# A change to a kernel

A Trainium2 kernel in Tile. Each change is traced through the code before it is run; then its result is given, and at the end why.

## The inputs

From the reference program:

~~~python
D_MODEL = 1024
BATCH = 1
SEQ = 512
DEPTH = 2
DEC_BATCH = 8
DEC_SEQ = 1
PAST_LEN = 2048
PAGE_SIZE = 128
N_A = DEPTH // 2
N_B = DEPTH - N_A
CONV_EXPAND = 2
D_CONV = CONV_EXPAND * D_MODEL
CONV_WIDTH = 3
N_HEADS = 16
HEAD_DIM = D_MODEL // N_HEADS
KV_HEADS = 4
GROUP = N_HEADS // KV_HEADS
D_ATTN = N_HEADS * HEAD_DIM
N_BRANCH = 3
CMP_STRIDE = 16
CMP_LEN = 2 * CMP_STRIDE
CMP_HIDDEN = HEAD_DIM
SEL_BLOCK = 64
SEL_TOPK = 16
WINDOW = 512
Q_BLOCK = 128
EPS = 1e-6
NEG = -1e30
FORCE = 1e9
SCALE = HEAD_DIM ** -0.5
kernel_name = 'yoco_shortconv_nsa_step'
_drawn_inputs = setup_inputs
def setup_inputs(seed: int = 0) -> dict:
    key = jax.random.key(seed)
    ks = jax.random.split(key, 20)
    n_pages = PAST_LEN // PAGE_SIZE
    n_used = DEC_BATCH * n_pages
    n_pool = n_used + max(1, n_used // 4)
    win_keep = min(WINDOW, PAST_LEN)
    def nrm(k, shape, scale):
        return jax.random.normal(k, shape, jnp.float32) * scale
    page_table = jax.random.permutation(ks[0], n_pool)[:n_used].reshape(DEC_BATCH, n_pages).astype(jnp.int32)
    return {
        'x_prompt': nrm(ks[1], (BATCH, SEQ, D_MODEL), 1.0),
        'x_sample': nrm(ks[2], (DEC_BATCH, DEC_SEQ, D_MODEL), 1.0),
        'cache_conv': nrm(ks[3], (N_A, DEC_BATCH, CONV_WIDTH - 1, D_CONV), 1.0),
        'cache_cmp_kv': nrm(ks[4], (n_pool, PAGE_SIZE, 2, KV_HEADS, HEAD_DIM), 1.0),
        'cache_sel_kv': nrm(ks[5], (n_pool, PAGE_SIZE, 2, KV_HEADS, HEAD_DIM), 1.0),
        'cache_win_kv': nrm(ks[6], (DEC_BATCH, win_keep, 2, KV_HEADS, HEAD_DIM), 1.0),
        'page_table': page_table,
        'norm_a': 1.0 + nrm(ks[7], (N_A, D_MODEL), 0.01),
        'conv_w_in': nrm(ks[8], (N_A, D_MODEL, 4 * D_CONV), D_MODEL ** -0.5),
        'conv_w': nrm(ks[9], (N_A, CONV_WIDTH, D_CONV), CONV_WIDTH ** -0.5),
        'conv_w_out': nrm(ks[10], (N_A, D_CONV, D_MODEL), D_CONV ** -0.5),
        'norm_kv': 1.0 + nrm(ks[11], (D_MODEL,), 0.01),
        'w_kv': nrm(ks[12], (D_MODEL, N_BRANCH * 2 * KV_HEADS * HEAD_DIM), D_MODEL ** -0.5),
        'cmp_pe': nrm(ks[13], (2, CMP_LEN, HEAD_DIM), 0.1),
        'cmp_w1': nrm(ks[14], (2, CMP_LEN * HEAD_DIM, CMP_HIDDEN), (CMP_LEN * HEAD_DIM) ** -0.5),
        'cmp_w2': nrm(ks[15], (2, CMP_HIDDEN, HEAD_DIM), CMP_HIDDEN ** -0.5),
        'norm_b': 1.0 + nrm(ks[16], (N_B, D_MODEL), 0.01),
        'w_qg': nrm(ks[17], (N_B, D_MODEL, 2 * D_ATTN + N_BRANCH * N_HEADS), D_MODEL ** -0.5),
        'w_o': nrm(ks[18], (N_B, D_ATTN, D_MODEL), D_ATTN ** -0.5),
        'norm_f': 1.0 + nrm(ks[19], (D_MODEL,), 0.01),
    }
def setup_inputs(seed=0):
    import zlib
    import numpy as np
    out = dict(_drawn_inputs(seed))
    spreads = {}
    factors = {'cache_cmp_kv': 2.849,
     'cache_sel_kv': 3.748,
     'norm_a': 3.998,
     'norm_kv': 28.914,
     'cmp_pe': 4.085,
     'norm_b': 8.0,
     'norm_f': 32.275}
    for name, (base, spread) in spreads.items():
        noise = np.random.default_rng([zlib.crc32(name.encode()), seed]).standard_normal(out[name].shape)
        drawn = base * np.exp(spread * noise) if base else spread * noise
        out[name] = __import__('jax').numpy.asarray(drawn.astype(out[name].dtype))
    for name, factor in factors.items():
        out[name] = (out[name] * factor).astype(out[name].dtype)
    return out
~~~

## The kernel

This version passes the check below. Parts that the changes do not touch are left out, as marked.

~~~python
from contextlib import ExitStack
import numpy as np
import concourse.bass as bass
import concourse.mybir as mybir
from concourse.masks import make_identity
F32 = mybir.dt.float32
F32R = mybir.dt.float32r
BF16 = mybir.dt.bfloat16
I32 = mybir.dt.int32
AF = mybir.ActivationFunctionType
ALU = mybir.AluOpType
AX = mybir.AxisListType
PSUM = bass.MemoryType.PSUM
DM = 1024
KT = 8
NT = 512
NS = 8
T = NT + NS
HT = T // 2
DC = 2048
EPS = 1e-6
SCALE = 0.125
NEG = -1e30
TOPK = 16
RK = 0.8
NR = 1
WN = 0
RV = 0.4
QORD = (0, 1, 2, 3)
RE = 0.8
FG = 2
SF = 2.0
WE = 13
CA = (1, 3)
TO = (4, 0, 1, 2, 3)
ZP = (0, 1, 2)
YP = (0, 1, 2)
SK = 1
PX = (1, 3, 5)
HV = ()
WL = 6
WJ = (1, 2, 4, 6)
CONSTS = (("grp", 128, 128), ("mem", 128, 30), ("mb", 128, 8), ("em", 128, 512), ("sel", 128, 32), ("mw", 128, 512),
          ("cm", 128, 128), ("lt", 128, 900))
NCONST = sum(c[2] for c in CONSTS)
def constants():
# ... lines 47 to 62 left out
    return np.ascontiguousarray(np.concatenate([np.asarray(c[nm], np.float32) for nm, _, _ in CONSTS], 1))
def dram(ap, offset, dims):
    return bass.AP(tensor=ap.tensor, offset=ap.offset + offset, ap=dims)
class Yoco:
    def __init__(self, tc, I, O):
        self.tc = tc
        self.nc = tc.nc
        self.I = I
        self.O = O
# ... lines 72 to 78 left out
    pr = None
    def split(self, hi, lo, src, scale=None):
        nc = self.nc
        if scale is None:
            nc.scalar.activation(hi, src, AF.Copy)
            nc.vector.tensor_tensor(lo, src, hi.bitcast(F32), op=ALU.subtract)
        else:
            nc.scalar.activation(hi, src, AF.Copy, scale=scale)
            nc.vector.scalar_tensor_tensor(lo, src, scale, hi.bitcast(F32), op0=ALU.mult, op1=ALU.subtract)
    def split_p(self, hi, lo, src):
        self.nc.scalar.activation(hi, src, AF.Copy)
        self.nc.gpsimd.tensor_tensor(lo, src, hi.bitcast(F32), op=ALU.subtract)
    def mm3(self, out, sh, sl, mh, ml, first, last):
        mm = self.nc.tensor.matmul
        mm(out, sh, mh, start=first, stop=False)
        mm(out, sl, mh, start=False, stop=False)
        mm(out, sh, ml, start=False, stop=last)
    def rsq(self, dst, src, n):
        nc = self.nc
        p = src.shape[0]
        nc.vector.tensor_scalar(dst, src, 1.0 / DM, EPS, op0=ALU.mult, op1=ALU.add)
        nc.gpsimd.tensor_tensor(dst, dst, self.mhalf[:p, :n], op=ALU.pow)
    def psum2(self):
        t = self.pm.tile([128, 2, 512], F32, name="mm", bufs=2)
        return t[:, :, 0:HT]
    def psum1(self):
        pool, name, bufs = self.ring[self.at_ring % len(self.ring)]
        self.at_ring += 1
        return pool.tile([128, 512], F32, name=name, bufs=bufs)
    def build(self):
        tc = self.tc
        self.left = lambda **k: tc.alloc_tile_pool(side="left", reuse_waits="tile", **k)
        self.right = lambda **k: tc.alloc_tile_pool(side="right", reuse_waits="tile", **k)
        self.ps = self.psum("ps")
# ... lines 113 to 116 left out
        self.OZS = self.hp.tile([128, KT, 40], F32R, name="OZS")
        self.hT = self.hp.tile([128, KT, T], F32, name="hT", tag="hT")
# ... lines 119 to 126 left out
        self.X16 = self.wp.tile([128, 2, KT, T], F32R, name="X16", tag="X16")
# ... lines 128 to 141 left out
        self.at = self.right(name="at", bufs=1)
# ... lines 143 to 154 left out
    def psum(self, name):
        return self.tc.alloc_tile_pool(name=name, bufs=1, space=PSUM, reuse_waits="tile")
    def slot(self, name, shape, dtype, tag):
        return self.gp.tile(shape, dtype, name=name, tag=tag)
    @staticmethod
    def weave(*gens):
        live = list(gens)
        acc = {}
        while live:
            for gw in list(live):
                g, w = gw
                acc[g] = acc.get(g, 0) + w
                while acc[g] >= 1:
                    acc[g] -= 1
                    if next(g, "end") == "end":
                        live.remove(gw)
                        break
    @staticmethod
    def mix(main, side, rate):
        acc = 0
        for _ in main:
            acc += rate
            while acc >= 1:
                acc -= 1
                next(side, None)
    @staticmethod
    def drain(side):
        for _ in side:
            pass
    def conv_steps(self):
        for jp in range(8):
            yield from self.conv_pair(jp)
            self.win_copy(jp)
            if jp == 7:
                self.conv_out()
            if jp in WJ:
                self.wo_prep(WJ.index(jp))
            if jp % 2 == 1:
                yield from self.w_out(jp // 2)
    def sample_steps(self):
        yield from self.sample_keys()
        yield from self.sample_values()
    def after_x(self):
        st = ExitStack()
        for i in self.x_done:
            st.enter_context(self.tc.issue_after(i.ins))
        return st
    def compress_steps(self):
        with self.after_x():
            self.conv_setup()
            self.w1_prep()
        for b in range(NS):
            yield from self.compress_sample(b)
    def setup(self):
        nc = self.nc
        I = self.I
        keep = self.keep
        self.ident = keep.tile([128, 128], F32, name="ident")
        make_identity(nc, self.ident)
        self.ones = keep.tile([128, 1], F32, name="ones")
        nc.vector.memset(self.ones, 1.0)
        self.r_h = keep.tile([128, 5], F32, name="r_h")
        self.mhalf = keep.tile([128, 8], F32, name="mhalf")
        nc.vector.memset(self.mhalf, -0.5)
        self.ptrow = keep.tile([1, 128], I32, name="ptrow")
        nc.gpsimd.dma_start(self.ptrow, dram(I["page_table"], 0, [[128, 1], [1, 128]]))
        io = self.cp.tile([128, KT], I32, name="io")
        nc.gpsimd.iota(io, pattern=[[1, KT]], base=0, channel_multiplier=KT)
        nc.vector.tensor_scalar(io, io, 63, None, op0=ALU.bitwise_and)
        self.iof = self.cp.tile([128, KT], F32, name="iof")
        nc.vector.tensor_copy(self.iof, io)
        self.cidx = keep.tile([128, NS, KT], I32, name="cidx")
# ... lines 227 to 229 left out
        for i, names in enumerate(((("norm_a", 8), ("conv_w", 48)), (("norm_kv", 8), ("norm_b", 8), ("cmp_pe", 32)))):
            n = sum(cnt for _, cnt in names)
            rows = self.cp.tile([64, 128], F32, name="rows%d" % i)
            cols = keep.tile([128, n], F32, name="cols%d" % i)
# ... lines 234 to 241 left out
    def columns(self, i):
        nc = self.nc
        cols, rows = self.cols[i], self.colrows[i]
        n = cols.shape[1]
        ps = self.psum1()
        nc.tensor.transpose(ps[:, :n], rows[:n, :], self.ident[:n, :n])
        nc.vector.tensor_copy(cols, ps[:, :n])
    def chunk_index(self):
        nc = self.nc
        pt = self.cp.tile([NS, 16], I32, name="pt")
        nc.gpsimd.dma_start(pt, self.I["page_table"])
        ptf = self.cp.tile([NS, 16], F32, name="ptf")
        nc.vector.tensor_copy(ptf, pt)
        pte = self.cp.tile([NS, 16, 8], F32, name="pte")
# ... lines 256 to 261 left out
    def col(self, nm, i):
        return self.colat[nm, i]
    def x_load(self):
        nc = self.nc
        I = self.I
        r = self.keep.tile([128, 5], F32, name="r_x")
        nc.vector.memset(r, 0.0)
        xt = [None] * 5
        for t in (4, 0, 1, 2, 3):
            x = self.cw.tile([128, DM], F32, name="xin%d" % t, tag="G" if t < 3 else "Gp", bufs=3 if t < 3 else 2)
# ... lines 272 to 276 left out
        for t in (4, 0, 1, 2, 3):
            p = 128 if t < 4 else NS
            junk = self.cw.tile([128, DM], BF16, name="xjunk", tag="th", bufs=2)
# ... lines 280 to 284 left out
        R = self.KX[0][:, :T]
# ... lines 286 to 310 left out
    def row_bcast(self, dst, r):
        nc = self.nc
        ps = self.psum1()
        for t in range(4):
            nc.tensor.transpose(ps[:, t * 128:(t + 1) * 128], r[:, t:t + 1].to_broadcast([128, 128]), self.ident)
        nc.vector.tensor_copy(dst[:, :NT], ps)
        ps = self.psum1()
        nc.tensor.transpose(ps[:, :NS], r[:NS, 4:5].to_broadcast([NS, 128]), self.ident[:NS, :NS])
        nc.vector.tensor_copy(dst[:, NT:], ps[:, :NS])
    def wload(self, srcs, scale=None, n=256, split=None):
        return self.wsplit(self.wraw(srcs, n), scale, split)
    def wraw(self, srcs, n=256):
        nc = self.nc
        raw = self.wtile("wraw", [128, 2048], F32, NR)
        r3 = raw[:, :KT * n].rearrange("p (a n) -> p a n", n=n) if n <= 256 else \
            raw.rearrange("p (a n) -> p a n", n=n)
        for off, w, src in srcs:
            (nc.sync if self.wide else nc.scalar).dma_start(r3[:, :, off:off + w], src)
        return r3
    def wtile(self, name, shape, dtype, n):
        i = self.at_w.get(name, 0)
        m = n + 1 if self.wide and n < (2 if name == "wraw" else 4) else n
        i %= m
        self.at_w[name] = (i + 1) % m
        if i >= n:
            return self.wq.tile(shape, dtype, name=name + "x", bufs=1)
        return self.wp.tile(shape, dtype, name=name, bufs=n)
    def wsplit(self, r3, scale, split=None):
        n = r3.shape[2]
        half = r3.shape[1] // 2
# ... lines 341 to 354 left out
    def conv_setup(self):
        nc = self.nc
        I = self.I
# ... lines 358 to 360 left out
        self.cbase = self.cp.tile([128, 16, NS], F32, name="cbase")
        self.uo = self.cp.tile([128, 16, 10], F32, name="uo")
        ps = self.psum1()
        for f in range(2):
            cc = self.cw.tile([128, 2, 8, 64], F32, name="G", tag="G", bufs=3).rearrange("p a b n -> p (a b n)")
# ... lines 366 to 369 left out
        cct = xp.tile([128, 16, NS, 2], F32, name="cct", bufs=1)
        nc.vector.tensor_copy(cct, ps[:, :256].rearrange("p (j b r) -> p j b r", b=NS, r=2))
        tmp = xp.tile([128, 16, NS], F32, name="cbt", bufs=1)
# ... lines 373 to 377 left out
    def gslot(self, j):
        g = self.GR[j % 8 // 4]
        return g[:, j % 4, 0, :], g[:, j % 4, 1, :]
    def conv_pair(self, jp):
        nc = self.nc
        I = self.I
        X = self.X16
        KX = self.KX
# ... lines 386 to 431 left out
    def win_copy(self, b):
        with self.tc.issue_after(self.marker.ins):
            self.nc.scalar.dma_start(dram(self.O["win_kv_s"], b * 512 * 512, [[7 * 512, 73], [1, 7 * 512]]),
                                     dram(self.I["cache_win_kv"], b * 512 * 512 + 512, [[7 * 512, 73], [1, 7 * 512]]))
    def w_out(self, grp):
        nc = self.nc
        I = self.I
# ... lines 439 to 460 left out
        acc = self.KX[6][:, :T]
# ... lines 462 to 475 left out
    def conv_out(self):
        nc = self.nc
        I, O = self.I, self.O
        for g in range(4):
# ... lines 480 to 485 left out
            nc.sync.dma_start(dram(O["conv_s"], DC + g * 512, [[2 * DC, NS], [1, 512]]), ob[2:10])
        nc.sync.dma_start(dram(O["conv_s"], 0, [[2 * DC, NS], [1, DC]]),
                          dram(I["cache_conv"], DC, [[2 * DC, NS], [1, DC]]))
    def w1_prep(self):
        nc = self.nc
        I = self.I
        cp = self.cp
        r5 = []
        for c in range(2):
            raw = self.cw.tile([128, 2, 8, 64], F32, name="G", tag="G", bufs=3)
            for f in range(2):
                nc.sync.dma_start(raw[:, f], dram(I["cmp_w1"], (c * 2 + f) * 65536, [[64, 128], [8192, KT], [1, 64]]))
            r5.append(raw)
        self.W1 = cp.tile([128, 2, 2, KT, 128], F32R, name="W1")
        for c in range(2):
            for f in range(2):
                e = slice(f * 64, f * 64 + 64)
                self.split(self.W1[:, 0, c, :, e], self.W1[:, 1, c, :, e], r5[c][:, f])
        self.pbias = self.keep.tile([64, 2], F32, name="pbias")
        ps = self.psum1()
        for c in range(2):
# ... lines 507 to 509 left out
            red = self.cp.tile([128, 64], F32, name="red", bufs=2)
# ... lines 511 to 513 left out
        w2 = cp.tile([128, 2, 64], F32, name="w2raw")
        for d in range(2):
            nc.sync.dma_start(w2[d * 64:(d + 1) * 64], dram(I["cmp_w2"], 0, [[64, 64], [4096, 2], [1, 64]]))
        self.W2 = cp.tile([128, 2, 2, 2, 64], F32R, name="W2")
        for d in range(2):
            self.split(self.W2[:, 0, :, d, :], self.W2[:, 1, :, d, :], w2)
        self.KKd = nc.dram_tensor("kk_scratch", (4, 128, 2, 1024), F32, kind="Internal").ap()
        self.VTd = nc.dram_tensor("vt_scratch", (4, 128, 2, 512), F32, kind="Internal").ap()
        self.WOd = nc.dram_tensor("wo_scratch", (4, 128, 2, 2, 1024), F32, kind="Internal").ap()
        self.KCd = nc.dram_tensor("kc_scratch", (NS, 128, 2, 128), F32, kind="Internal").ap()
        self.VCd = nc.dram_tensor("vc_scratch", (NS, 128, 256), F32, kind="Internal").ap()
    def compress_sample(self, b):
# ... lines 526 to 528 left out
        acc = [self.ps.tile([128, 512], F32, name="acc0", bufs=1), self.ps.tile([128, 512], F32, name="acc1", bufs=1)]
        for kt in range(KT):
            G = cp.tile([128, 2, 8, 64], F32, name="G", tag="G", bufs=3)
            nc.gpsimd.indirect_dma_start(out=G.rearrange("p i c d -> p (i c d)"), out_offset=None, in_=table,
                                         in_offset=bass.IndirectOffsetOnAxis(ap=self.cidx[:, b, kt:kt + 1], axis=0))
            Gp = cp.tile([128, 8, 128], F32, name="Gp", tag="Gp", bufs=2)
            src = G.rearrange("p i c d -> p c i d")
# ... lines 536 to 540 left out
            for c in range(2):
# ... lines 542 to 544 left out
                th = cp.tile([128, 512], F32R, name="th", tag="th", bufs=2)
                tl = cp.tile([128, 512], F32R, name="tl", tag="tl", bufs=2)
                self.split(th, tl, ps)
                self.mm3(acc[c], self.W1[:, 0, c, kt], self.W1[:, 1, c, kt], th, tl, kt == 0, kt == KT - 1)
            yield
# ... lines 550 to 552 left out
    def compress_tail(self, acc, c, n, b):
# ... lines 554 to 557 left out
        t = cp.tile([64, 512], F32, name="ct", bufs=1)
        t = t[:, :4 * n].rearrange("p (h n) -> p h n", h=4)
        nc.scalar.activation(t, a[64:128], AF.Copy)
        pre = cp.tile([64, 512], F32, name="cpre", bufs=1)
        p3 = pre[:, :4 * n].rearrange("p (h n) -> p h n", h=4)
        nc.gpsimd.memset(p3[:, :, m:n], 0.0)
        nc.vector.tensor_tensor(p3[:, :, :m], a[0:64, :, 0:m], t[:, :, 1:n], op=ALU.add)
        pre = pre[:, :4 * n]
        nc.scalar.activation(pre, pre, AF.Silu, bias=self.pbias[:, c:c + 1])
        HL = cp.tile([128, 512], F32R, name="chl", bufs=1)[:, :4 * n]
        nc.scalar.activation(HL[0:64], pre, AF.Copy)
        nc.vector.tensor_tensor(HL[64:128], pre, HL[0:64].bitcast(F32), op=ALU.subtract)
        ps = self.psum1()
        if c == 0:
# ... lines 572 to 574 left out
            p3 = ps[:, :4 * n].rearrange("p (h n) -> p h n", h=4)
            if b is None:
                self.split(self.KC[:, 0], self.KC[:, 1], p3)
            else:
                kc = cp.tile([128, 2, 128], F32, name="kc", bufs=1)
                for o in range(2):
                    nc.scalar.activation(kc[o * 64:(o + 1) * 64],
                                         p3[o * 64:(o + 1) * 64].rearrange("p (a o) n -> p a o n", o=2)[:, :, o, :],
                                         AF.Copy)
                nc.sync.dma_start(self.KCd[b], kc)
        else:
            for h in range(4):
# ... lines 587 to 589 left out
            vc = cp.tile([128, 256], F32, name="vc", bufs=1)
            v3 = vc[:n].rearrange("p (h d) -> p h d", d=64)
            nc.scalar.activation(v3, p4[:, 0], AF.Copy)
            nc.vector.tensor_tensor(v3, p4[:, 1], v3, op=ALU.add)
            if b is None:
                self.split(self.VC[0:32, :, 0:64], self.VC[0:32, :, 64:128], v3)
                for o in range(1, 4):
                    nc.gpsimd.tensor_copy(self.VC[o * 32:o * 32 + 32], self.VC[0:32].bitcast(F32))
            else:
                nc.sync.dma_start(self.VCd[b], vc)
    def kv_init(self):
        nc = self.nc
        self.SZ = self.slot("SZ", [128, KT, T], F32, "gr0")
        self.RB = self.slot("RB", [128, T], F32, "kx0")
        self.VC = self.slot("VC", [128, 4, 128], F32R, "kx1")
        self.KC = self.slot("KC", [128, 2, 4, 32], F32R, "kx2")
        XS = self.XS = self.slot("XS", [128, KT, 40], F32R, "kx5")
        self.gt = self.slot("gt", [128, 4, 48], F32, "kx6")
        self.KN = self.keep.tile([128, 2, 2, NS], F32, name="KN")
        self.fg = self.keep.tile([128, 3], F32, name="fg")
        self.CD = []
        nc.gpsimd.memset(self.OZS.bitcast(F32), 0.0)
        X = self.X16 = self.wp.tile([128, 2, KT, T], F32R, name="X16", tag="X16")
        for k in range(KT):
# ... lines 614 to 618 left out
    def h_store(self):
        nc = self.nc
        self.hd = nc.dram_tensor("h_scratch", (T, DM), F32, kind="Internal").ap()
        for t in range(5):
            p = 128 if t < 4 else NS
            for s in range(2):
# ... lines 625 to 627 left out
                ht = self.cw.tile([128, 512], F32, name="ht", tag="tl" if s else "th", bufs=2)
# ... lines 629 to 633 left out
                yield
    def kv_load(self, br, c):
        return self.wraw([(0, 256, dram(self.I["w_kv"], br * 512 + c * 256, [[1536, 128], [128 * 1536, KT], [1, 256]]))])
    def kv_work(self, br, c, wt):
        nc = self.nc
        O = self.O
        X = self.X16
        XS = self.XS
# ... lines 642 to 644 left out
        if br == 0:
            CD = self.cw.tile([128, 4, 256], F32, name="CD", tag="G", bufs=3)
            self.CD.append(CD)
        else:
            CD = self.kvp.tile([128, 4, 256], F32, name="kvt", bufs=2)
            self.kvt = CD
        for tp in range(2):
            ps2 = self.pm.tile([128, 2, 512], F32, name="mm", bufs=2)
# ... lines 653 to 666 left out
        ps = self.psum1()
# ... lines 668 to 671 left out
        kvs = self.keep.tile([NS, 256], F32, name="kvs", bufs=1)
# ... lines 673 to 689 left out
    def kv_first(self):
        for c in range(2):
            yield from self.kv_work(0, c, self.wsplit(self.kv_load(0, c), "norm_kv"))
    def prompt_compress(self):
        for c in range(2):
            yield from self.compress_prompt(self.CD[c], c)
    def kvz_steps(self):
        items = [(self.kv_load, self.kv_work, (br, c), "norm_kv") for br in (1, 2) for c in range(2)]
        items += [(self.z_load, self.z_work, (hp, gp), "norm_b") for hp in range(2) for gp in range(2)]
        load = lambda i: items[i][0](*items[i][2])
# ... lines 700 to 702 left out
        for i, (_, work, a, _) in enumerate(items):
            if i + 1 < len(items):
                nxt = self.wsplit(raw, items[i + 1][3])
            if i + 2 < len(items):
                raw = load(i + 2)
            for _ in work(*a, wt):
# ... lines 709 to 714 left out
    def kv_prep(self, br, c, kvt):
        nc = self.nc
        if c == 0:
            for kvh in range(4):
                kd = self.kvp.tile([128, 4, 2, 64], F32, name="kd", bufs=1)
                nc.gpsimd.tensor_copy(kd, kvt[:, :, kvh * 64:kvh * 64 + 64][:, :, None, :].to_broadcast([128, 4, 2, 64]))
                yield
                ps = self.psum1()
                for t in range(4):
                    nc.tensor.transpose(ps[:, t * 128:(t + 1) * 128], kd[:, t].rearrange("p u d -> p (u d)"), self.ident)
                st = self.kvp.tile([128, 2, 512], F32R, name="st", bufs=2)
                self.split(st[:, 0], st[:, 1], ps)
                nc.gpsimd.dma_start(dram(self.KKd, kvh * 128 * 2048 + (2 - br) * 512, [[2048, 128], [1024, 2], [1, 512]]),
                                    st.bitcast(F32))
                yield
        else:
            for h2 in range(2):
                st = self.kvp.tile([128, 2, 512], F32R, name="st", bufs=2)
                s4 = st.rearrange("p h (t n) -> p h t n", t=4)
                self.split_p(s4[:, :, :, 0:64], s4[:, :, :, 64:128],
                             kvt[:, :, h2 * 128:(h2 + 1) * 128].rearrange("p t (h d) -> p h t d", h=2))
                nc.gpsimd.dma_start(dram(self.VTd, h2 * 2 * 128 * 1024 + (br - 1) * 512,
                                         [[1024, 128], [128 * 1024, 2], [1, 512]]), st.bitcast(F32))
                yield
    def compress_prompt(self, CD, c):
        nc = self.nc
        TP = [self.cw.tile([128, KT, 4, 32], F32R, name="TP%d" % s, tag="Gp", bufs=2) for s in range(2)]
        for hp in range(2):
# ... lines 743 to 745 left out
            for h2 in range(2):
                v = ps[h2 * 64:(h2 + 1) * 64].rearrange("p (n k i) -> p i k n", k=KT, i=2)
                for i in range(2):
                    q = slice(i * 64, (i + 1) * 64)
                    self.split(TP[0][q, :, 2 * hp + h2, :], TP[1][q, :, 2 * hp + h2, :], v[:, i])
            yield
        acc = self.ps.tile([128, 512], F32, name="acc%d" % c, bufs=1)
# ... lines 753 to 759 left out
    def product(self, wt, g2, m):
        X = self.X16
        ps = self.psum2()
        for k in range(KT):
            wh, wl = wt[k // 4]
            for half in range(2):
                s = slice(half * HT, (half + 1) * HT)
                self.mm3(ps[:m, half, :], wh[:, k % 4, g2 * 128:g2 * 128 + m], wl[:, k % 4, g2 * 128:g2 * 128 + m],
                         X[:, 0, k, s], X[:, 1, k, s], k == 0, k == KT - 1)
            if k % 2:
                yield
        return ps
    def qz_load(self, base, hp, gp):
        return self.wraw([(g * 128 + h2 * 64, 64,
                           dram(self.I["w_qg"], base + hp * 512 + h2 * 256 + gp * 128 + g * 64,
                                [[2096, 128], [128 * 2096, KT], [1, 64]]))
                          for g in range(2) for h2 in range(2)])
    def z_load(self, hp, gp):
        return self.qz_load(1072, hp, gp)
    def z_work(self, hp, gp, wt):
        nc = self.nc
        two = lambda ap: ap.rearrange("p (a n) -> p a n", a=2)
        for g2 in range(2):
            ps = yield from self.product(wt, g2, 128)
            z = self.SZ[:, hp * 4 + gp * 2 + g2, :]
            nc.vector.tensor_tensor(two(z), ps, two(self.RB), op=ALU.mult)
            nc.scalar.activation(z, z, AF.Silu)
    def q_steps(self):
        nc = self.nc
        I = self.I
        QA = self.hp.tile([128, 2, 4, NT], F32R, name="QA", tag="hT")
        QB = self.slot("QB", [128, 2, 4, NT], F32R, "gr1")
        self.QK = [QA[:, 0], QA[:, 1], QB[:, 0], QB[:, 1]]
        self.QS = self.keep.tile([128, KT, NS], F32, name="QS")
        two = lambda ap: ap.rearrange("p (a n) -> p a n", a=2)
        for hp in range(2):
            for gp in range(2):
                wt = self.wsplit(self.qz_load(0, hp, gp), "norm_b")
                for g2 in range(2):
# ... lines 799 to 803 left out
                    for h2 in range(2):
                        a = slice(h2 * 64, h2 * 64 + 64)
                        o = slice(64 - h2 * 64, 128 - h2 * 64)
                        QK = self.QK[hp * 2 + h2]
                        nc.scalar.activation(QK[a, g], q[a, :NT], AF.Copy)
                        nc.vector.tensor_tensor(QK[o, g], q[a, :NT], QK[a, g].bitcast(F32), op=ALU.subtract)
        wt = self.wload([(0, 48, dram(I["w_qg"], 1024, [[2096, 128], [128 * 2096, KT], [1, 48]]))], "norm_b", n=48)
        ps = yield from self.product(wt, 0, 48)
# ... lines 812 to 814 left out
        ps = self.psum1()
# ... lines 816 to 819 left out
        gs = self.keep.tile([NS, 48], F32, name="gs")
        nc.vector.tensor_copy(gs, ps[:NS, 192:240])
        gd = nc.dram_tensor("gate_scratch", (NS, 48), F32, kind="Internal").ap()
        nc.sync.dma_start(gd, gs)
        nc.sync.dma_start(self.fg, dram(gd, 0, [[3, 128], [1, 3]]))
    def load_consts(self, pool, names):
        o = 0
        for nm, p, w in CONSTS:
            if nm in names:
                t = self.cst[nm] = pool.tile([p, w], F32, name="c_" + nm)
                self.nc.sync.dma_start(t, dram(self.I["consts"], o, [[NCONST, p], [1, w]]))
            if nm == "lt":
                self.lt_at = o
            o += w
    def attention(self, side):
        self.px = self.psum("px")
        self.ring = [(self.ps, "tr", 2), (self.px, "tx", 2)]
        self.pr = self.left(name="pr", bufs=1)
        self.load_consts(self.pr, ("mw", "cm"))
        self.PB = [self.pr.tile([128, 512], F32R, name="pb%d" % i) for i in range(2)]
        for t in self.PB:
            self.nc.gpsimd.memset(t.bitcast(F32), 0.0)
        acc = 0
        out = None
        for _ in self.prompt_steps():
            if out is None and self.last_head:
                self.drain(side)
                self.at.release()
                self.ow = self.right(name="ow", bufs=1)
                out = self.out_steps()
# ... lines 850 to 855 left out
        self.ow.release()
        self.pr.release()
        self.px.release()
        self.ps.release()
    def psum_s(self):
        return self.px.tile([128, 512], F32, name="s", bufs=2)
    def prompt_steps(self):
        tiles = [(kvh, qt) for kvh in range(4) for qt in QORD]
        prev = None
        self.done = []
        heads = {}
        ahead = self.prompt_head(0, heads)
        for i, (kvh, qt) in enumerate(tiles):
            if qt == QORD[0]:
                for _ in ahead:
                    yield
                self.last_head = kvh == 3
            elif qt == QORD[1] and kvh < 3:
                ahead = self.prompt_head(kvh + 1, heads)
            H = heads[kvh]
            P = []
            scores = self.prompt_scores(H, kvh, qt, P)
            if prev:
                acc = 0
                for k, _ in enumerate(self.prompt_values(*prev)):
                    acc += SF * 4 / (2 * tiles[i - 1][1] + 3)
                    while acc >= 1:
                        acc -= 1
                        next(scores, None)
                    if k % 2 and qt != QORD[0]:
                        next(ahead, None)
                    yield
            for _ in scores:
                yield
            prev = (heads[kvh], kvh, qt, P)
            self.last_scores = i == len(tiles) - 1
            yield
        yield from self.prompt_values(*prev)
    def prompt_head(self, kvh, heads):
        nc = self.nc
        at = self.pr
        KK = at.tile([128, 2, 1056], F32R, name="KK", bufs=2)
        VT = at.tile([128, 2, 4, 128], F32R, name="VT", bufs=2)
        heads[kvh] = (KK, VT)
        for s in range(2):
            nc.vector.tensor_copy(KK[:, s, 0:32], self.KC[:, s, kvh, :].bitcast(F32))
        nc.gpsimd.dma_start(KK[:, :, 32:].bitcast(F32), self.KKd[kvh])
        nc.gpsimd.dma_start(VT.rearrange("p b t d -> p b (t d)").bitcast(F32), self.VTd[kvh])
        yield
    def prompt_scores(self, H, kvh, qt, P):
        nc = self.nc
        at = self.pr
        KK = H[0]
        qs = slice(qt * 128, (qt + 1) * 128)
        W = 128 * (qt + 1)
        MW = self.cst["mw"][:, 512 - W:]
        CM = self.cst["cm"][:, qt * 32:qt * 32 + 32]
        QK = self.QK[kvh][:, :, qs]
        st = at.tile([128, 3, 4, 3], F32, name="pst", bufs=2)
        mx, l, f = st[:, 0], st[:, 1], st[:, 2]
        PC = at.tile([128, 4, 32], F32, name="PC", bufs=3)
        apart = qt in CA
        if apart:
            psc = self.psum1()
            for g in range(4):
                for s in range(2):
                    nc.tensor.matmul(psc[:, g * 32:g * 32 + 32], QK[:, g], KK[:, s, 0:32], start=s == 0, stop=s == 1)
            for g in range(4):
                nc.vector.tensor_tensor_reduce(out=PC[:, g], in0=psc[:, g * 32:g * 32 + 32], in1=CM, scale=-SCALE,
                                               scalar=1e28, op0=ALU.add, op1=ALU.min, accum_out=mx[:, g, 0:1])
        for g in range(4):
            pw = self.psum_s()
            ranges = []
            if apart:
                win = pw[:, :W]
                ranges += [(win, slice(32, 32 + W))]
            else:
                win, cmp_ = pw[:, 32:32 + W], pw[:, 0:32]
                ranges.append((pw[:, :32 + W], slice(0, 32 + W)))
            if qt < 2:
                b = 0 if apart else 32
# ... lines 937 to 943 left out
            p = at.tile([128, 2, 384 + 128 * (qt % 2)], F32, name="pp%d" % (qt % 2), bufs=4)
# ... lines 945 to 953 left out
            if g == (0 if apart else 3):
                nc.gpsimd.tensor_tensor(PC, PC, mx[:, :, 0:1].to_broadcast([128, 4, 32]), op=ALU.subtract)
                nc.scalar.activation(PC, PC, AF.Exp, scale=-1.0)
                nc.vector.tensor_reduce(l[:, :, 0], PC, axis=AX.X, op=ALU.add)
            if g % FG == FG - 1:
                gs = slice(g - FG + 1, g + 1)
                last = g == (FG - 1 if apart else 3)
                bs = [(gs, slice(1, 3))] + ([(slice(0, 4), slice(0, 1))] if last else [])
                gates = self.gt[:, qt, kvh * 12:kvh * 12 + 12].rearrange("p (g b) -> p g b", b=3)
                for gs, b in bs:
                    nc.vector.tensor_scalar(f[:, gs, b], l[:, gs, b], 1e-30, None, op0=ALU.max)
                    nc.vector.reciprocal(f[:, gs, b], f[:, gs, b])
                for g2 in range(g - FG + 1, g + 1):
                    for i in range(2):
                        nc.gpsimd.tensor_scalar(P[g2][:, i, :W], P[g2][:, i, :W], f[:, g2, i + 1:i + 2],
                                                gates[:, g2, i + 1:i + 2], op0=ALU.mult, op1=ALU.mult)
                if last:
                    nc.vector.tensor_tensor(f[:, :, 0], f[:, :, 0], gates[:, :, 0], op=ALU.mult)
                    nc.gpsimd.tensor_tensor(PC, PC, f[:, :, 0:1].to_broadcast([128, 4, 32]), op=ALU.mult)
            if g == 3:
                P.append(PC)
            yield
    def prompt_values(self, H, kvh, qt, P):
        nc = self.nc
        at = self.pr
        hp, h2 = divmod(kvh, 2)
        qs = slice(qt * 128, (qt + 1) * 128)
        VT = H[1]
        blocks = []
        for b in range(2):
            for t in range(qt + 1):
                blocks.append(([P[g][:, b, t * 128:(t + 1) * 128] for g in range(4)], 128, VT[:, b, t]))
        blocks.append((None, 128, self.VC[:, kvh]))
        acc = self.ps.tile([128, 512], F32, name="acc0", bufs=1)
        for i, (src, n, v) in enumerate(blocks):
            ps = self.psum1()
            if src:
                for g in range(4):
                    nc.tensor.transpose(ps[:, g * 128:(g + 1) * 128], src[g], self.ident)
                ph = at.tile([128, 512], F32R, name="pth", bufs=3)
                pl = at.tile([128, 512], F32R, name="ptl", bufs=3)
                self.split(ph, pl, ps)
            else:
                nc.tensor.transpose(ps[:, :128], P[4].rearrange("p g n -> p (g n)"), self.ident)
                ph, pl = self.PB
                for g in range(4):
                    r = slice(g * 32, g * 32 + 32)
                    c = slice(g * 128, g * 128 + 128)
                    self.split(ph[r, c], pl[r, c], ps[r, :128])
            nc.tensor.matmul(acc, v, ph, start=i == 0, stop=False)
            nc.tensor.matmul(acc, v, pl, start=False, stop=i == len(blocks) - 1)
            yield
        a = slice(h2 * 64, h2 * 64 + 64)
        o = slice(64 - h2 * 64, 128 - h2 * 64)
        t1 = self.slot("ot", [128, 512], F32, "kx0")
        nc.scalar.activation(t1[a], acc[o], AF.Copy)
        nc.vector.tensor_tensor(t1[a], acc[a], t1[a], op=ALU.add)
        sz = self.SZ[a, hp * 4:hp * 4 + 4, qs]
        nc.gpsimd.tensor_tensor(sz, sz, t1[a].rearrange("p (g n) -> p g n", g=4), op=ALU.mult)
        if kvh == 3:
            self.done.append(qt)
    def sample_setup(self):
        self.cst = {}
        self.load_consts(self.at, ("grp", "mem", "mb", "em", "sel"))
        self.S = self.at.tile([128, 2704], F32, name="S")
    def raw_t(self):
        self.n_raw += 1
        if self.pr and self.n_raw % (3 + SK) >= 3:
            return self.pr.tile([128, 4, 256], F32, name="skv2", bufs=SK)
        return self.at.tile([128, 4, 256], F32, name="skv", bufs=3)
    def raw_v(self):
        self.n_val += 1
        if self.n_val % 3 == 0:
            return self.raw_t()
        return self.at.tile([128, 2, 512], F32, name="kt", bufs=4).rearrange("p a (b n) -> p (a b) n", b=2)
    def sample_keys(self):
        nc = self.nc
        at = self.at
        I = self.I
        cst = self.cst
        S = self.S
        raw_t = self.raw_t
        QF = at.tile([128, 2, 128], F32, name="QF")
        QZ = at.tile([128, 2, NS, 32], F32, name="QZ")
        sm = at.tile([128, 16], F32, name="sm")
        mb = at.tile([128, 32], F32, name="mblk")
# ... lines 1040 to 1043 left out
        for kvh in range(4):
# ... lines 1045 to 1052 left out
        def scores(out, par, rhs, first, last):
            one = None
            for hp in (1, 0):
                for j in (3, 0, 1, 2):
                    with self.tc.issue_after(one.ins) if one else ExitStack():
                        m = nc.tensor.matmul(out[j * 32:j * 32 + 32], QZ[:, hp, 2 * j + par], rhs(j, hp),
                                             start=first and hp == 1, stop=last and hp == 0)
                    one = one or m
# ... lines 1061 to 1063 left out
        acc = self.ps.tile([128, 512], F32, name="acc1", bufs=1)
# ... lines 1065 to 1076 left out
        ps = self.psum1()
# ... lines 1078 to 1080 left out
        ps = self.psum1()
# ... lines 1082 to 1084 left out
        ps = self.psum1()
# ... lines 1086 to 1103 left out
        for br in range(2):
            base = 2056 * br
            for c in range(4 if br == 0 else 1):
                d = S[:, base + c * 512:base + (c + 1) * 512]
                acc = self.ps.tile([128, 512], F32, name="acc1", bufs=1)
                for par in range(2):
                    for half in range(2):
                        kt = []
                        for i in range(2):
                            raw = raw_t()
                            pair = at.tile([128, 2, 512], F32, name="kt", bufs=4)
# ... lines 1115 to 1157 left out
    def sample_values(self):
        nc = self.nc
        at = self.at
        cst = self.cst
        S = self.S
        raw_t = self.raw_t
        OS = at.tile([128, KT, NS], F32, name="OS")
        PT = at.tile([128, 22, 128], F32, name="PT")
# ... lines 1166 to 1178 left out
        for br in range(2):
# ... lines 1180 to 1184 left out
        acc = self.ps.tile([128, 512], F32, name="acc1", bufs=1)
        for par in range(2):
            def values(t, rhs, after=None):
                first = after
                for j in (3, 0, 1, 2):
                    with self.tc.issue_after(first.ins) if first else ExitStack():
                        m = nc.tensor.matmul(acc[j * 32:j * 32 + 32, par * 256:par * 256 + 256],
                                             PT[:, t, j * 32:j * 32 + 32], rhs(j),
                                             start=par == 0 and t == 20, stop=par == 1 and t == 18)
                    first = first or m
                return first
# ... lines 1196 to 1213 left out
        ps = self.ps.tile([128, 512], F32, name="acc1", bufs=1)
# ... lines 1215 to 1220 left out
        yield
    def pages(self, raw, at, n, kv):
        nc = self.nc
        _, vals = nc.values_load_multi_w_load_instructions(
            self.ptrow[0:1, at:at + n], engines=[mybir.EngineType.SP], min_val=0, max_val=159,
            skip_runtime_bounds_check_because="page numbers are rows of the pool")
        for pg, v in enumerate(vals):
            src = self.I["cache_sel_kv"][bass.ds(v, 1)].rearrange("a t c h d -> (a t) c (h d)")[:, kv, :]
            nc.sync.dma_start(raw[:, pg, :], src)
    def load_keys(self, raw, br, bs, pg):
        for i, b in enumerate(bs):
            r = raw[:, 2 * i:2 * i + 2]
            if br == 0:
                self.pages(r, b * 16 + pg, 2, 0)
            else:
                self.nc.sync.dma_start(r, dram(self.I["cache_win_kv"], (b * 512 + pg * 128) * 512,
                                               [[512, 128], [128 * 512, 2], [1, 256]]))
    def load_values(self, raw, br, par, pg):
        if br == 0:
            for j in range(4):
                self.pages(raw[:, j:j + 1], (2 * j + par) * 16 + pg, 1, 1)
        else:
            self.nc.sync.dma_start(raw, dram(self.I["cache_win_kv"], (par * 512 + pg * 128) * 512 + 256,
                                             [[512, 128], [2 * 512 * 512, 4], [1, 256]]))
    def psum_o(self):
        pool, name, bufs = ((self.ps, "acc1", 1), (self.px, "tx", 2), (self.px, "tx", 2))[self.at_out % 3]
        self.at_out += 1
        return pool.tile([128, 512], F32, name=name, bufs=bufs)
    def wo_prep(self, cc):
        raw = self.wtile("wraw", [128, 2048], F32, NR)
        r3 = raw.rearrange("p (a n) -> p a n", n=256)
        for hp in range(2):
            for h2 in range(2):
                self.nc.sync.dma_start(r3[h2 * 64:(h2 + 1) * 64, hp * 4:hp * 4 + 4, :],
                                       dram(self.I["w_o"], (hp * 512 + h2 * 256) * DM + cc * 256,
                                            [[DM, 64], [64 * DM, 4], [1, 256]]))
        for hp, parts in enumerate(self.wsplit(r3, None, self.split_p)):
            for s, x in enumerate(parts):
                self.nc.sync.dma_start(self.WOd[cc, :, s, hp], x.rearrange("p a n -> p (a n)").bitcast(F32))
    def out_steps(self):
        nc = self.nc
        I, O = self.I, self.O
        op = self.ow
        self.ring = [(self.ps, "tr", 2)]
        W = self.W = []
        spare = self.pr.tile([128, 2, 4, 128], F32R, name="VT", bufs=2)
        zs = self.pr.tile([128, 2, 1056], F32R, name="KK", bufs=2)
        nf = op.tile([128, DM], F32, name="nf")
        nc.sync.dma_start(nf, dram(I["norm_f"], 0, [[0, 128], [1, DM]]))
        for cc in range(4):
            w = self.hp.tile([128, 2, 2, 4, 256], F32R, name="wo0", tag="hT") if cc == 0 else \
                op.tile([128, 2, 2, 4, 256], F32R, name="wo", bufs=3)
# ... lines 1273 to 1276 left out
        zl1 = self.pr.tile([128, 4, 256], F32R, name="skv2", bufs=SK)
        flat = lambda ap: ap.rearrange("p (k n) -> p k n", k=KT)
        Z = [(flat(zs[:, 0, :1024]), flat(zs[:, 1, :1024])),
             (flat(spare.rearrange("p b t d -> p (b t d)")), flat(zl1.rearrange("p a n -> p (a n)")))]
        iz = 0
        for t in TO:
            n = 128 if t < 4 else NS
            final = t == TO[-1]
            y = op.tile([128, DM], F32, name="y", bufs=2)
            nc.sync.dma_start(y[:n], self.hd[t * 128:t * 128 + n])
            ss = op.tile([128, 5], F32, name="ss", bufs=2)
# ... lines 1288 to 1305 left out
            for cc in range(4):
# ... lines 1307 to 1323 left out
                junk = op.tile([128, 256], BF16, name="yj", bufs=1)
# ... lines 1325 to 1340 left out
    def out_half(self, ps, zh, zl, cc, hp):
        h, l = self.W[cc]
        for g in range(4):
            kt = hp * 4 + g
            self.mm3(ps, zh[:, kt], zl[:, kt], h[:, hp, g], l[:, hp, g], kt == 0, kt == KT - 1)
_OUTS = (("y_p", (1, 512, 1024)), ("y_s", (8, 1, 1024)), ("conv_p", (1, 1, 2, 2048)), ("conv_s", (1, 8, 2, 2048)),
# ... lines 1347 to 1349 left out
def kernel(**inputs):
# ... lines 1351 to 1354 left out
    arrays, I, O = {}, {}, {}
    named = {k: np.ascontiguousarray(v) for k, v in inputs.items()}
    named["consts"] = constants()
    for name, a in named.items():
        arrays[f"in_{name}"] = a
        I[name] = nc.dram_tensor(f"in_{name}", a.shape, mybir.dt.from_np(a.dtype), kind="ExternalInput").ap()
    for name, shape in _OUTS:
        O[name] = nc.dram_tensor(f"out_{name}", shape, F32, kind="ExternalOutput").ap()
# ... lines 1363 to 1367 left out
~~~

## The check

Each version is built for the chip and then run in the instruction-level simulator with its race detector on. The run must end, and the outputs must be finite and agree with the reference within bounds. A version can fail by a data race, a semaphore race, a deadlock, NaN or inf, wrong values, a read of memory that it has not written, or a refusal by the build. The simulator fills memory that was never written with NaN and refuses most reads of bytes that still belong to an earlier tile. Tile gives a tile its slot at its first write; tiles of one tag take their slots in the order in which the code first writes them, while other ready work may be reordered; a deadlock over slots is found when the kernel is built. The race detector takes semaphore waits and drains, with what follows from them, as order. Queue order serves between TensorE's matmuls and transposes, except in the row-tile case below; on another engine it does not order a compute instruction's write after an earlier compute instruction's read, whatever the distance. It also counts as data races, when nothing orders them, two engines on one PSUM bank and 32-partition quadrant, reads included; two matmuls from different row tiles of one tiling mode into one bank and quadrant; and two Pool instructions in which different Q7 cores both read or both write the same 16 partitions, the cores being counted from each operand's start partition. A wait on an engine's compute instruction covers its earlier compute instructions. Most reads of SBUF or PSUM bytes last written under another tensor's name are refused, padding included.

## Change 1, to the kernel above

~~~diff
--- before.py
+++ after.py
@@ -34,7 +34,7 @@
 CA = (1, 3)
 TO = (4, 0, 1, 2, 3)
 ZP = (0, 1, 2)
-YP = (0, 1, 2)
+YP = (0, 1, 2, 4)
 SK = 1
 PX = (1, 3, 5)
 HV = ()
@@ -517,7 +517,7 @@
         self.W2 = cp.tile([128, 2, 2, 2, 64], F32R, name="W2")
         for d in range(2):
             self.split(self.W2[:, 0, :, d, :], self.W2[:, 1, :, d, :], w2)
-        self.KKd = nc.dram_tensor("kk_scratch", (4, 128, 2, 1024), F32, kind="Internal").ap()
+        self.KKd = nc.dram_tensor("kk_scratch", (4, 128, 2, 1056), F32, kind="Internal").ap()
         self.VTd = nc.dram_tensor("vt_scratch", (4, 128, 2, 512), F32, kind="Internal").ap()
         self.WOd = nc.dram_tensor("wo_scratch", (4, 128, 2, 2, 1024), F32, kind="Internal").ap()
         self.KCd = nc.dram_tensor("kc_scratch", (NS, 128, 2, 128), F32, kind="Internal").ap()
@@ -575,6 +575,9 @@
             p3 = ps[:, :4 * n].rearrange("p (h n) -> p h n", h=4)
             if b is None:
                 self.split(self.KC[:, 0], self.KC[:, 1], p3)
+                for h in range(4):
+                    nc.sync.dma_start(dram(self.KKd, h * 128 * 2112, [[2112, 128], [1056, 2], [1, 32]]),
+                                      self.KC[:, :, h, :].bitcast(F32))
             else:
                 kc = cp.tile([128, 2, 128], F32, name="kc", bufs=1)
                 for o in range(2):
@@ -724,7 +727,7 @@
                     nc.tensor.transpose(ps[:, t * 128:(t + 1) * 128], kd[:, t].rearrange("p u d -> p (u d)"), self.ident)
                 st = self.kvp.tile([128, 2, 512], F32R, name="st", bufs=2)
                 self.split(st[:, 0], st[:, 1], ps)
-                nc.gpsimd.dma_start(dram(self.KKd, kvh * 128 * 2048 + (2 - br) * 512, [[2048, 128], [1024, 2], [1, 512]]),
+                nc.gpsimd.dma_start(dram(self.KKd, kvh * 128 * 2112 + 32 + (2 - br) * 512, [[2112, 128], [1056, 2], [1, 512]]),
                                     st.bitcast(F32))
                 yield
         else:
@@ -836,9 +839,6 @@
         self.ring = [(self.ps, "tr", 2), (self.px, "tx", 2)]
         self.pr = self.left(name="pr", bufs=1)
         self.load_consts(self.pr, ("mw", "cm"))
-        self.PB = [self.pr.tile([128, 512], F32R, name="pb%d" % i) for i in range(2)]
-        for t in self.PB:
-            self.nc.gpsimd.memset(t.bitcast(F32), 0.0)
         acc = 0
         out = None
         for _ in self.prompt_steps():
@@ -897,9 +897,7 @@
         KK = at.tile([128, 2, 1056], F32R, name="KK", bufs=2)
         VT = at.tile([128, 2, 4, 128], F32R, name="VT", bufs=2)
         heads[kvh] = (KK, VT)
-        for s in range(2):
-            nc.vector.tensor_copy(KK[:, s, 0:32], self.KC[:, s, kvh, :].bitcast(F32))
-        nc.gpsimd.dma_start(KK[:, :, 32:].bitcast(F32), self.KKd[kvh])
+        nc.gpsimd.dma_start(KK.bitcast(F32), self.KKd[kvh])
         nc.gpsimd.dma_start(VT.rearrange("p b t d -> p b (t d)").bitcast(F32), self.VTd[kvh])
         yield
     def prompt_scores(self, H, kvh, qt, P):
@@ -995,13 +993,17 @@
                 self.split(ph, pl, ps)
             else:
                 nc.tensor.transpose(ps[:, :128], P[4].rearrange("p g n -> p (g n)"), self.ident)
-                ph, pl = self.PB
-                for g in range(4):
-                    r = slice(g * 32, g * 32 + 32)
-                    c = slice(g * 128, g * 128 + 128)
-                    self.split(ph[r, c], pl[r, c], ps[r, :128])
+                ph, pl = (at.tile([128, 128], F32R, name="pb%d" % x, bufs=2) for x in range(2))
+                self.split(ph, pl, ps[:, :128])
+                for x in (ph, pl):
+                    for g in range(4):
+                        r = slice(g * 32, g * 32 + 32)
+                        nc.tensor.matmul(acc[:, g * 128:g * 128 + 128], v[r], x[r], start=False,
+                                         stop=x is pl and g == 3)
+                yield
+                continue
             nc.tensor.matmul(acc, v, ph, start=i == 0, stop=False)
-            nc.tensor.matmul(acc, v, pl, start=False, stop=i == len(blocks) - 1)
+            nc.tensor.matmul(acc, v, pl, start=False, stop=False)
             yield
         a = slice(h2 * 64, h2 * 64 + 64)
         o = slice(64 - h2 * 64, 128 - h2 * 64)
~~~

### Trace

**Step 1. The hunks.**
- `YP` gains 4. Its use is left out (`out_steps`).
- `KKd` grows to (4, 128, 2, 1056), 2112 floats per row.
- `compress_tail`, `b is None`, `c == 0`: four sync DMAs copy `KC[:, :, h, :]` into `KKd` columns 0..31 of each half.
- `kv_prep`: the `KKd` store takes strides 2112 and 1056 and an offset of +32.
- `attention`: the two zeroed [128, 512] `PB` tiles and their Pool memsets go.
- `prompt_head`: the two vector copies from `KC` go, and one gpsimd DMA fills all of `KK`.
- `prompt_values`, compressed block: new tiles `pb0` and `pb1`, [128, 128] F32R, bufs=2, one split, eight 32-row matmuls into `acc` (tag `acc0`, one PSUM bank). The ordinary second matmul now has `stop=False`.

**Step 2. Is every byte of `KKd[kvh]` written, and in bounds?**
Per head the base is kvh·128·2112, and the half stride is 1056.
- The `KC` store covers columns 0..31. Its source `KC[:, :, h, :]` has shape [128, 2, 32], which matches `[[2112,128],[1056,2],[1,32]]`.
- br = 2: offset 32, columns 32..543.
- br = 1: offset 32 + 512 = 544, columns 544..1055.

The union is 0..1055 without overlap. The last element, for kvh = 3, br = 1, partition 127, half 1, is 3·270336 + 544 + 127·2112 + 1056 + 511 = 1081343. The tensor holds 4·270336 = 1081344 elements, so the write ends on the final one.
In SBUF the old code placed `KKd` column j at `KK` column 32 + j. The new layout puts the same data in the same `KK` columns, so the scores see what they saw before.

**Step 3. Is the new `KC` store legal and ordered?**
Source and destination are both F32 after the bitcast, so no cast is needed and the sync queue may issue it. Runs are 32 floats, contiguous. The store reads `KC` directly after `self.split(self.KC[:, 0], self.KC[:, 1], p3)` writes all of [128, 2, 4, 32], and Tile tracks that tile dependency.
The reader `nc.gpsimd.dma_start(KK.bitcast(F32), self.KKd[kvh])` relies on the dependency on the DRAM tensor, written through `dram(self.KKd, ...)` under the same tensor name. The call order of `prompt_compress` and `attention` lies in `build`, which is partly left out. The removed copies read `KC` at that same point in `prompt_head`, so `compress_tail` is traced before it and the new store precedes the load in program order.

**Step 4. What goes with the removed blocks?**
The vector copies ordered `KK[:, s, 0:32]` after `KC`. The DMA chain through `KKd` now carries that order. The `PB` memsets supplied zeros off the diagonal blocks, and nothing printed reads those zeros any more.
`pb0` and `pb1` are written whole by `self.split(ph, pl, ps[:, :128])`. `ps[:, :128]` is written whole by the transpose of `PC` as [128, 128]. No unwritten byte is read.
Space: the old tiles took 2 × 2048 B = 4096 B per partition, the new take 2 tags × 2 bufs × 512 B = 2048 B. The pool shrinks.
Slots: each tile (kvh, qt) takes one of each tag, and its last readers are matmuls traced straight after, so the third allocation waits on finished readers and no cycle forms.

**Step 5. Are the values right?**
After the transpose, `ps[g*32 + n, q] = PC[q, g, n]`. The old product contracted 128 rows of `VC[:, kvh]` against a block-diagonal operand, which gives for columns g·128.. the sum over n of `VC[g*32+n]` times `ps[g*32+n, q]`. The new matmul with `v[r]`, `x[r]` forms exactly that sum. `VC` rows 32..127 are copies of rows 0..31 by the `gpsimd.tensor_copy` loop.
Written bits: for qt = 0 the blocks are i = 0, 1, 2. Block 0 has `start=True` over all of `acc`, setting every bit, so the eight `start=False` matmuls add. For qt = 3 there are nine blocks and the same holds at i = 8. `stop=True` comes once, on `pl`, g = 3; the earlier matmuls close no group. The arithmetic agrees with the old code, and the yield count per block stays one.

**Step 6. Where do the eight matmuls sit in the array and in PSUM?**
The operands start at partition g·32 with 32 rows, and the output has 128 partitions.

| g | operand partitions | row tile | output bytes in `acc` | quadrants |
|---|---|---|---|---|
| 0 | 0..31 | 0 | 0..511 | 0..3 |
| 1 | 32..63 | 32 | 512..1023 | 0..3 |
| 2 | 64..95 | 64 | 1024..1535 | 0..3 |
| 3 | 96..127 | 96 | 1536..2047 | 0..3 |

The Trainium skill, "TensorE: Matmul & The Clock Gate", states that the row of the tile position comes from the operands' start partition, with 0, 32, 64 and 96 allowed, and that matmuls in distinct row groups run concurrently. The positions are therefore legal, and the four are different row tiles of one 32×128 tiling mode.
`acc` is [128, 512] F32, 2048 B per partition: one bank. All four row tiles write that bank in all four quadrants.

**Step 7. Does anything order g = 0 against g = 1?**
Both wait on the split: `ph` from ScalarE, `pl` from VectorE. Those waits cover the producers, not the previous matmul. Between `matmul(acc[:, 0:128], v[0:32], ph[0:32])` and `matmul(acc[:, 128:256], v[32:64], ph[32:64])` stands no instruction, drain or wait. Tile gives two TensorE instructions queue order only. The check accepts that order except across row tiles, and counts two matmuls from different row tiles of one mode into one bank and quadrant as a race.
Disjoint columns do not help: the Trainium skill, "PSUM — Partial Sum Buffer", states that a different address in the same bank and quadrant still collides, and that row tiles of one mode writing there raise the collision error. Nor do the outputs differ by quadrant, unlike `scores`, whose `out[j*32:j*32+32]` are column tiles.
The pair is met at the first tile, kvh = 0, qt = 0, block i = 2, and again in all 16 tiles, on every schedule.

**Step 8. The remaining place.**
The lines that read `YP` are left out of `out_steps`, so its effect cannot be traced. `out_steps` is created only once `last_head` is true, at kvh = 3, after the first compressed block of kvh = 0 has been traced.

**Step 9. Weighing.**
The `KKd` layout, coverage, space and values close. The certain fault is the unordered row-tile matmuls into the single bank of `acc0`. The operands obey the printed position rules, so a build refusal ranks lower, though a builder check on these matmuls cannot be excluded from the printed lines. The forecast is a data race reported on `acc` between the g = 0 and g = 1 matmuls of the first compressed block.

Verdict before the run: it fails with a data race (chance of passing: 6 in 100).

### Result

The version failed with a data race.

~~~text
PsumBankConflict: PSUM bank conflict (core 0): PE WRITE(acc0_11164) and the earlier PE WRITE(acc0_11164) both use PSUM bank 2, partitions 0-31, and nothing orders them: the earlier instruction is PE instruction #7128 and engine PE is only synchronized with PE instructions through #7118. PSUM collision: two Tensor Engine matmuls from different row tiles (stationary operands at SBUF partitions 0 and 32, tiling mode 32x128) write the same PSUM bank quadrant (partitions 0-127 and 0-127) without ordering. The PE array runs different row tiles of one tiling mode concurrently; on trn2 this is NRT error 1004 (PSUM_COLLISION) at 4 or more fp32 columns per matmul and silently wrong sums at 1-2 columns.
Prior Instruction I-11313 :  PE Matmult wait:S[Activation_49]>=699 out=[dt.float32@acc0_11164_set:[[512, 128], [1, 128]]] in=[dt.float32r@pb0_11309_set:[[128, 32], [1, 128]], dt.float32r@VC_7220_set:[[512, 32], [1, 128]]] start_tensor_calc=False stop_tensor_calc=False tile_size=(32, 128) tile_position=(0, 0) 
Current Instruction I-11314 :  PE Matmult out=[dt.float32@acc0_11164_set+128:[[512, 128], [1, 128]]] in=[dt.float32r@pb0_11309_set+4096:[[128, 32], [1, 128]], dt.float32r@VC_7220_set+16384:[[512, 32], [1, 128]]] start_tensor_calc=False stop_tensor_calc=False tile_size=(32, 128) tile_position=(32, 0) 
~~~

## Trying a fix

Steps 6 and 7 found this fault: I-11313 and I-11314 are the `pb0` matmuls for g = 0 and 1, at row positions 0 and 32, both writing `acc0_11164` in bank 2 unordered. A repair must keep every product on one row tile.

~~~diff
--- before.py
+++ after.py
@@ -993,16 +993,11 @@
                 self.split(ph, pl, ps)
             else:
-                nc.tensor.transpose(ps[:, :128], P[4].rearrange("p g n -> p (g n)"), self.ident)
-                ph, pl = (at.tile([128, 128], F32R, name="pb%d" % x, bufs=2) for x in range(2))
-                self.split(ph, pl, ps[:, :128])
-                for x in (ph, pl):
-                    for g in range(4):
-                        r = slice(g * 32, g * 32 + 32)
-                        nc.tensor.matmul(acc[:, g * 128:g * 128 + 128], v[r], x[r], start=False,
-                                         stop=x is pl and g == 3)
-                yield
-                continue
+                for g in range(4):
+                    nc.tensor.transpose(ps[:32, g * 128:(g + 1) * 128], P[4][:, g], self.ident)
+                ph, pl = (at.tile([32, 512], F32R, name="pb%d" % x, bufs=1) for x in range(2))
+                self.split(ph, pl, ps[:32])
+                v = v[:32]
             nc.tensor.matmul(acc, v, ph, start=i == 0, stop=False)
-            nc.tensor.matmul(acc, v, pl, start=False, stop=False)
+            nc.tensor.matmul(acc, v, pl, start=False, stop=i == len(blocks) - 1)
             yield
         a = slice(h2 * 64, h2 * 64 + 64)
~~~

Four transposes put each head's 32 rows on partitions 0 to 31, so both products use row tile 0 and queue order serves. The sums are unchanged, because `VC` rows 0 to 31 are the source of the copies. Two [32, 512] tiles with bufs=1 take 4096 bytes per partition, as the base's `PB` did. The transposes' 32-partition output is a new form, and `YP` with 4 acts in left-out lines; that remains the larger risk. Chance of passing: 81 in 100.

The patched version passed the check.

The pass confirms the cure: the two products share row tile 0, with no wait added (not run on a chip). The cause's "must keep every product on one row tile" is too strong, as a wait or separate banks also serve. The patch gives up the second buffer of `pb0` and `pb1` and their smaller space: 4096 bytes, not 2048. `prompt_values` no longer reads the copies in `VC` rows 32 to 127. `YP` is not proven alone.

## Why change 1 failed

The rule comes from the message, and the Trainium skill, "PSUM — Partial Sum Buffer", agrees: different row tiles of one mode may not write one bank and quadrant unordered. The earlier kernel was protected because its matmuls into `acc` contracted all 128 rows, here against the zeroed `PB`. A chip would be harmed too: that page reports error 1004 from 4 fp32 columns per matmul, and these write 128 (not run on a chip).

The trace in hindsight. Steps 6 and 7 decided it, and both hold. The run of the change settles step 9's doubt: the build accepted the 32-row matmuls. Step 3 rested partly on the left-out `build`, and step 8 left `YP` untraced. The patched version keeps `YP`, the `KKd` layout and the `KC` store, so in the simulator steps 2, 3 and 8 hide no fault. It reshapes `pb0` and `pb1`; but the change itself reached the simulator, so the build found no lack of space and no deadlock over those slots. Of step 5, the sum over 32 rows is borne out for `VC` rows 0 to 31; the form with `v[r]` at four start partitions is not, since the patched version replaces it.

To carry over. When a change runs matmuls on partition slices such as `v[r], x[r]`, list each one's row tile against the PSUM bank and quadrants it writes. Two row tiles of one tiling mode in one bank and quadrant need a wait, an explicit drain, or separate banks or quadrants; disjoint columns and queue order do not serve. Bringing the slices to one start partition also cures it.
